# A change to a kernel

A Trainium2 kernel in Tile. Each change is traced through the code before it is run; then its result is given, and at the end why.

## The inputs

From the reference program:

~~~python
D_MODEL = 2048
BATCH = 1
SEQ = 256
DEPTH = 1
CHUNK = 64
Q_BLOCK = 128
D_MIX = D_MODEL
HGRN_WIDTH = D_MIX // 2
HGRN_DK = 128
HGRN_HEADS = HGRN_WIDTH // HGRN_DK
HGRN_DV = HGRN_WIDTH // HGRN_HEADS
FOX_WIDTH = D_MIX - HGRN_WIDTH
FOX_HEAD_DIM = 128
FOX_HEADS = FOX_WIDTH // FOX_HEAD_DIM
D_FF = ((8 * D_MODEL // 3 + 255) // 256) * 256
CONV_WIDTH = 3
EPS = 1e-6
FOX_GATE_BIAS_OFFSET = 2.0
IN_SIZES = (HGRN_HEADS * HGRN_DK, HGRN_HEADS * HGRN_DK, HGRN_WIDTH, HGRN_WIDTH,
            FOX_WIDTH, FOX_WIDTH, FOX_WIDTH, FOX_HEADS)
D_IN = sum(IN_SIZES)
DEPTH_2 = 2
N_MEM = 256
N_A_LAYERS = DEPTH_2 // 2
N_B_LAYERS = DEPTH_2 - N_A_LAYERS
HEAD_DIM = 128
MIX_WIDTH = D_MODEL
MEM_HEADS = 4
MEM_WIDTH = MEM_HEADS * HEAD_DIM
BRANCH_WIDTH = MIX_WIDTH - MEM_WIDTH
POOL_WINDOWS = (2, 4, 8, 16)
N_POOL_GROUPS = len(POOL_WINDOWS)
POOL_GROUP = BRANCH_WIDTH // N_POOL_GROUPS
MOBA_HEADS = BRANCH_WIDTH // HEAD_DIM
MOBA_BLOCK = 256
MOBA_TOPK = 3
Q_CHUNK = 64
def setup_inputs(seed=0):
    out = dict(first_inputs(seed))
    for name, value in second_inputs(seed + 1).items():
        if name != "x":
            out[name + "_2"] = value
    return out
def setup_inputs(seed=0):
    import zlib
    import numpy as np
    out = dict(_drawn_inputs(seed))
    spreads = {}
    factors = {'norm1_gain': 2.711,
     'hgrn_norm_gain': 6.517,
     'fox_gate_bias': 3.856,
     'norm2_gain': 4.063,
     'ffn_conv_b': 6.037,
     'final_norm_gain': 2.738,
     'mem_2': 3.74,
     'w_mem_kv_2': 3.602,
     'pool_scale_2': 8.0}
    for name, (base, spread) in spreads.items():
        noise = np.random.default_rng([zlib.crc32(name.encode()), seed]).standard_normal(out[name].shape)
        drawn = base * np.exp(spread * noise) if base else spread * noise
        out[name] = __import__('jax').numpy.asarray(drawn.astype(out[name].dtype))
    for name, factor in factors.items():
        out[name] = (out[name] * factor).astype(out[name].dtype)
    return out
~~~

## The kernel

This version passes the check below. Parts that the changes do not touch are left out, as marked.

~~~python
import math
from contextlib import ExitStack
import numpy as np
import concourse.bass as bass
import concourse.tile as tile
from concourse import mybir
from concourse._compat import with_exitstack
F32 = mybir.dt.float32
F32R = mybir.dt.float32r
U32 = mybir.dt.uint32
AF = mybir.ActivationFunctionType
OP = mybir.AluOpType
AX = mybir.AxisListType
PSUM = bass.MemoryType.PSUM
P = 128
S = 256
D = 2048
KT = D // P
EPS = 1e-6
LN_EPS = 1e-5
ALPHA = 4 ** 0.25
DH = 128
SCALE = DH ** -0.5
FB = 11
NEG = -1e30
WINDOWS = (2, 4, 8, 16)
PG = 384
C_IDENT, C_TRI, C_ONES = range(3)
X_CQ, X_C2, X_CK, X_TRI, X_IDENT, X_MASK = range(6)
COLS = {}
# ... lines 31 to 35 left out
NCOLS = _at
@with_exitstack
def block_kernel(ctx, tc, a, out):
# ... lines 39 to 41 left out
    WB, HB, LB, DS = 6, 3, 3, 2
    cpool = ctx.enter_context(tc.tile_pool(name="cpool", bufs=1))
    wpool = ctx.enter_context(tc.tile_pool(name="wpool", bufs=1))
    opool = ctx.enter_context(tc.tile_pool(name="opool", bufs=1))
    ps_acc = ctx.enter_context(tc.tile_pool(name="ps_acc", bufs=4, space=PSUM))
    ps_sc = ctx.enter_context(tc.tile_pool(name="ps_sc", bufs=2, space=PSUM))
    ps_tr = ctx.enter_context(tc.tile_pool(name="ps_tr", bufs=2, space=PSUM))
    def acc():
        return ps_acc.tile([P, 512], F32, tag="acc", name="acc")
    def sc():
        return ps_sc.tile([P, 512], F32, tag="sc", name="sc")
    def tr():
        return ps_tr.tile([P, 512], F32, tag="tr", name="tr")
    consts = cpool.tile([P, 3, P], F32, name="consts")
    cols = cpool.tile([P, NCOLS], F32, name="cols")
    keepr = cpool.tile([P, 2, P], F32R, name="keepr")
    sel = cpool.tile([16, 18], F32, name="sel")
    selr = cpool.tile([16, 16], F32R, name="selr")
    small = cpool.tile([P, 512], F32, name="small")
# ... lines 61 to 64 left out
    def tiny(w):
        o = n_small[0]
        n_small[0] += w
        assert n_small[0] <= 512
        return small[:, o:o + w]
    def col(name, i=0):
        o = COLS[name][0] + i
        return cols[:, o:o + 1]
    tasks = []
    OPS = {}
    CONC = 3
    clock = [0.0]
    class Task:
        def __init__(self, gen, name, delay):
            self.gen, self.name, self.done = gen, name, False
            self.ready = clock[0] + delay
        def step(self):
            try:
                d = next(self.gen)
                self.ready = clock[0] + (2 if d is None else d)
            except StopIteration:
                self.done = True
                tasks.remove(self)
    def advance(force=False):
        for t in tasks[:CONC]:
            if t.ready <= clock[0]:
                t.step()
                return
        if force and tasks:
            min(tasks[:CONC], key=lambda t: t.ready).step()
    def spawn(gen, name, delay=3):
        t = Task(gen, name, delay)
        tasks.append(t)
        return t
    forced = {}
    def finish(t):
        while not t.done:
            forced[t.name] = forced.get(t.name, 0) + 1
            clock[0] += 0.01
            advance(True)
    def drain():
        while tasks:
            forced["drain"] = forced.get("drain", 0) + 1
            clock[0] += 0.01
            advance(True)
    def operand(key):
        while key not in OPS:
            forced[key[0]] = forced.get(key[0], 0) + 1
            assert tasks, key
            clock[0] += 0.01
            advance(True)
        return OPS[key]
    steps = []
    def gemm(src, opname, kps, N, post, pre=None):
        n = len(kps)
        cell = {}
        for i, kp in enumerate(kps):
            ap, kk = src(kp)
            steps.append(dict(ap=ap, kk=kk, N=N, op=(opname, kp), first=i == 0, last=i == n - 1, cell=cell,
                              post=post, pre=pre if i == 0 else None))
    def load(s, parts=False):
        w = wpool.tile([P, 2, 512], F32, tag="w", name="w", bufs=WB)
        s["w"] = w
        for j in range(2 if parts else 1):
            js = slice(j, j + 1) if parts else slice(0, s["kk"])
            nc.sync.dma_start(w[:, js, :s["N"]], s["ap"][:, js, :])
    def split(s, parts=False):
        kk, N = s["kk"], s["N"]
        wh = wpool.tile([P, 2, 512], F32R, tag="wh", name="wh", bufs=HB)
        wl = wpool.tile([P, 2, 512], F32R, tag="wl", name="wl", bufs=LB)
        for js in [slice(j, j + 1) for j in range(kk)] if parts else [slice(0, kk)]:
            w, h, l = (x[:, js, :N] for x in (s["w"], wh, wl))
            act.activation(h, w, AF.Copy)
            dve.tensor_tensor(out=l, in0=w, in1=h.bitcast(F32), op=OP.subtract)
        s["wh"], s["wl"] = wh, wl
    def products(s):
# ... lines 141 to 156 left out
        if s["last"]:
            s["post"](cell["ps"])
    def tiles_of(arr, n):
        return lambda kp: (arr[n, kp], 2)
    def new_pair(tag, bufs):
        h = opool.tile([P, 2, S], F32R, tag=tag + "h", name=tag + "h", bufs=bufs)
        l = opool.tile([P, 2, S], F32R, tag=tag + "l", name=tag + "l", bufs=bufs)
        return h, l
    def split_scaled(h, l, src, scale):
        act.activation(h, src, AF.Identity, scale=scale)
        dve.scalar_tensor_tensor(out=l, in0=src, scalar=scale, in1=h.bitcast(F32), op0=OP.mult, op1=OP.subtract)
    def split_plain(h, l, src):
        act.activation(h, src, AF.Copy)
        dve.tensor_tensor(out=l, in0=src, in1=h.bitcast(F32), op=OP.subtract)
    def rsqrt(y, v, w):
        t = tiny(w)
        act.activation(t, v, AF.Sqrt)
        yield 1
        dve.reciprocal(y, t)
        dve.tensor_tensor(out=t, in0=y, in1=y, op=OP.mult)
        dve.tensor_tensor(out=t, in0=t, in1=v, op=OP.mult)
        dve.tensor_scalar(t, t, -0.5, 1.5, OP.mult, OP.add)
        dve.tensor_tensor(out=y, in0=y, in1=t, op=OP.mult)
    def transposes(src_of, n):
        ps = tr()
        for i in range(n):
            pe.transpose(ps[:, i * P:(i + 1) * P], src_of(i), ident)
        return ps
    def bcast_row(dst, src):
        nc.sync.dma_start(dst, src.partition_broadcast(P))
    p1 = ExitStack()
    s1 = p1.enter_context(tc.tile_pool(name="s1", bufs=1))
    NRING = 26
    def s2(dt=F32):
        return s1.tile([P, 512], dt, tag="s2", name="s2", bufs=NRING)
    ostore = s1.tile([P, 2, 1024], F32, name="ostore")
    kf = s1.tile([P, 2, 1032], F32, name="kf")
    attn = [s1.tile([P, 4, P], F32, name=f"attn{i}") for i in range(2)]
    foxb = s1.tile([P, 8], F32, name="foxb")
    constr = s1.tile([P, 4, P], F32R, name="constr")
    hmask = s1.tile([P, 4, P], U32, name="hmask")
    lbc = s1.tile([P, 6, 8], F32, name="lbc")
    cT = s1.tile([16, S], F32R, name="cT")
    rs1 = tiny(2)
    rsq1 = tiny(2)
    H1 = {}
    def rms_scale(ss, y, yq=None):
        v = tiny(2)
        dve.tensor_scalar(v, ss, 1.0 / D, EPS, OP.mult, OP.add)
        yield from rsqrt(y, v, 2)
        if yq is not None:
            dve.tensor_scalar(yq, y, SCALE, 0.0, OP.mult, OP.add)
    def prologue_norm():
        sq = tiny(8)
        xs = []
        for i in range(8):
            xs.append(s2())
            nc.sync.dma_start(xs[i], a["x"][i % 2 * P:(i % 2 + 1) * P, i // 2 * 512:(i // 2 + 1) * 512])
        nc.sync.dma_start(hmask, a["hmask"])
        xc = [s2(), s2()]
        nc.sync.dma_start(xc[0], a["constx"][:, :4 * P])
        nc.sync.dma_start(xc[1][:, :2 * P], a["constx"][:, 4 * P:])
        nc.sync.dma_start(sel, a["sel"])
        nc.sync.dma_start(foxb, a["foxb"].partition_broadcast(P))
        yield 6
        for i in range(8):
            act.activation(xs[i], xs[i], AF.Square, accum_out=sq[:, i % 2 * 4 + i // 2:i % 2 * 4 + i // 2 + 1])
            yield 1
        yield 2
        ss = tiny(2)
        dve.tensor_reduce(out=ss, in_=sq.rearrange("p (t c) -> p t c", t=2), axis=AX.X, op=OP.add)
        dve.tensor_copy(selr, sel[:, :16])
        dve.tensor_copy(constr, xc[0].rearrange("p (i j) -> p i j", j=P))
        dve.tensor_copy(keepr, xc[1][:, :2 * P].rearrange("p (i j) -> p i j", j=P))
        yield from rms_scale(ss, rs1, rsq1)
    def prologue_lb():
        o = COLS["lb"][0]
        l0, l1 = cols[:, o:o + 8], cols[:, o + 8:o + 16]
        m, e0, e1, r = (lbc[:, i, :] for i in range(4))
        dve.tensor_tensor(out=m, in0=l0, in1=l1, op=OP.max)
        dve.tensor_tensor(out=e0, in0=l0, in1=m, op=OP.subtract)
        dve.tensor_tensor(out=e1, in0=l1, in1=m, op=OP.subtract)
        act.activation(lbc[:, 1:3, :], lbc[:, 1:3, :], AF.Exp)
        yield
        dve.tensor_tensor(out=r, in0=e0, in1=e1, op=OP.add)
        dve.reciprocal(r, r)
        dve.tensor_tensor(out=lbc[:, 4, :], in0=e0, in1=r, op=OP.mult)
    def hgrn_gates(hf):
        st = H1[hf]
        lbb, omb = s2(), s2()
        ps = tr()
        for h in range(4):
            pe.matmul(ps[:, h * P:(h + 1) * P], lbc[:, 4, 4 * hf + h:4 * hf + h + 1].to_broadcast([P, P]), ident,
                      start=True, stop=True)
        act.activation(lbb, ps, AF.Copy)
        dve.tensor_scalar(omb, ps, -1.0, 1.0, OP.mult, OP.add)
        st["k"] = []
        yield 3
        for t in range(2):
            f, k = st["sg"][t], s2()
            dve.tensor_tensor(out=f, in0=f, in1=omb, op=OP.mult)
            dve.tensor_tensor(out=f, in0=f, in1=lbb, op=OP.add)
            dve.tensor_scalar(k, f, -1.0, 1.0, OP.mult, OP.add)
            st["k"].append(k)
            yield 3
        for t in range(2):
            act.activation(st["sg"][t], st["sg"][t], AF.Ln)
            yield 2
        st["lh"] = []
        for t in range(2):
            lh, ll = s2(F32R), s2(F32R)
            split_plain(lh, ll, st["sg"][t])
            st["lh"].append((lh, ll))
        yield 3
        st["eq"], st["k2"], st["k1"], st["e3"] = [], [], [], []
        def sums(c, t):
            ps = tr()
            pe.matmul(ps, constr[:, c, :], st["lh"][t][0], start=True, stop=False)
            pe.matmul(ps, constr[:, c, :], st["lh"][t][1], start=False, stop=True)
            return ps
        for t in range(2):
            k = st["k"][t]
            eq, e2, en, e3 = s2(), s2(), s2(), s2()
            ps = sums(X_CQ, t)
            act.activation(eq, ps, AF.Exp)
            act.activation(en[:64], ps[:64], AF.Exp, scale=-1.0)
            yield 2
            ps = sums(X_C2, t)
            act.activation(e2, ps, AF.Exp)
            dve.tensor_tensor(out=en[:64], in0=en[:64], in1=k[:64], op=OP.mult)
            yield 2
            dve.tensor_tensor(out=e2, in0=e2, in1=k, op=OP.mult)
            ps = sums(X_CK if t == 0 else X_TRI, t)
            act.activation(e3, ps, AF.Exp)
            yield 2
            if t == 0:
                dve.tensor_tensor(out=e3, in0=e3, in1=k, op=OP.mult)
            st["eq"].append(eq)
            st["k2"].append(e2)
            st["k1"].append(en)
            st["e3"].append(e3)
    def hgrn_f_post(hf):
        def post(ps):
            st = H1[hf] = {"sg": [s2(), s2()]}
            for t in range(2):
                act.activation(st["sg"][t], ps[t], AF.Sigmoid, scale=rs1[:, t:t + 1])
            st["gates"] = spawn(hgrn_gates(hf), "gates")
        return post
    def hgrn_q_post(hf):
        def post(ps):
            st = H1[hf]
            finish(st["gates"])
            dve.scalar_tensor_tensor(out=st["e3"][1], in0=ps[1], scalar=rsq1[:, 1:2], in1=st["e3"][1],
                                     op0=OP.mult, op1=OP.mult)
            for t in range(2):
                dve.scalar_tensor_tensor(out=st["eq"][t], in0=ps[t], scalar=rsq1[:, t:t + 1], in1=st["eq"][t],
                                         op0=OP.mult, op1=OP.mult)
            st["attn"] = spawn(hgrn_attn(hf), "hattn")
        return post
    def hgrn_attn(hf):
        st = H1[hf]
        hs = lambda x, i: x[:, i * P:(i + 1) * P]
        ps = transposes(lambda i: hs(st["e3"][1], i), 4)
# ... lines 320 to 323 left out
        for t in range(2):
# ... lines 325 to 343 left out
            A = attn[t]
# ... lines 345 to 347 left out
            yield
    def hgrn_i_post(hf):
        def post(ps):
            st = H1[hf]
            st["v"] = [s2(), s2()]
            for t in range(2):
                act.activation(st["v"][t], ps[t], AF.Copy, scale=rs1[:, t:t + 1])
            finish(st["attn"])
            st["o"] = spawn(hgrn_o(hf), "ho")
        return post
    def hgrn_o(hf):
        st = H1[hf]
        hs = lambda x, i: x[:, i * P:(i + 1) * P]
        v = st["v"]
        ps = tr()
# ... lines 363 to 369 left out
        sq = s2()
# ... lines 371 to 389 left out
        yield
    def hgrn_g_post(hf):
        def post(ps):
            st = H1[hf]
            sl = [s2(), s2()]
            for t in range(2):
                act.activation(sl[t], ps[t], AF.Silu, scale=rs1[:, t:t + 1])
            finish(st["o"])
            spawn(hgrn_mix(hf, sl), "hmix")
        return post
    def hgrn_mix(hf, sl):
        ot = ostore[:, :, hf * 512:(hf + 1) * 512]
        for t in range(2):
            dve.tensor_tensor(out=sl[t], in0=sl[t], in1=ot[:, t, :], op=OP.mult)
        yield 3
        for hp in range(2):
            ps = transposes(lambda i: sl[i % 2][:, (2 * hp + i // 2) * P:(2 * hp + i // 2 + 1) * P], 4)
            h, l = new_pair("B", 8)
            split_scaled(h, l, ps.rearrange("p (j s) -> p j s", j=2), col("hg"))
            OPS["mix", 2 * hf + hp] = (h, l)
            yield
    fox = {}
    held = [0]
    def fox_k_post(n):
        def post(ps):
            for t in range(2):
                act.activation(kf[:, t, n * 344:(n + 1) * 344], ps[t][:, :344], AF.Copy, scale=rs1[:, t:t + 1])
            if n == 2:
                fox["gate"] = spawn(fox_gate(), "fgate")
                fox["k"] = spawn(fox_k(), "fk")
        return post
    def fox_gate():
        w = s2().rearrange("p (i j) -> p i j", j=16)
        z, m, b, e, c = (w[:, i, :].rearrange("p (t h) -> p t h", t=2) for i in range(5))
        dve.tensor_tensor(out=z, in0=kf[:, :, 1024:1032], in1=foxb.unsqueeze(1).to_broadcast([P, 2, 8]), op=OP.add)
        dve.tensor_scalar(m, z, 0.0, 0.0, OP.min, OP.add)
        dve.tensor_scalar(b, z, 0.0, 0.0, OP.max, OP.add)
        dve.tensor_tensor(out=e, in0=m, in1=b, op=OP.subtract)
        act.activation(e, e, AF.Exp)
        yield
        act.activation(e, e, AF.Ln, bias=consts[:, C_ONES, 0:1])
        dve.tensor_tensor(out=m, in0=m, in1=e, op=OP.subtract)
        yield
        ps = tr()
        pe.matmul(ps[:, 0:8], consts[:, C_TRI, :], m[:, 0, :], start=True, stop=True)
        pe.matmul(ps[:, 8:16], consts[:, C_TRI, :], m[:, 1, :], start=True, stop=False)
# ... lines 436 to 438 left out
        chl = s1.tile([P, 2, 2, 8], F32R, name="chl")
        c3 = cs.rearrange("p (t h) -> p t h", t=2)
        dve.tensor_copy(chl[:, :, 0, :], c3)
        dve.tensor_tensor(out=chl[:, :, 1, :], in0=c3, in1=chl[:, :, 0, :].bitcast(F32), op=OP.subtract)
        yield
        ps = tr()
        for t in range(2):
            pe.transpose(ps[:16, t * P:(t + 1) * P], chl[:, t].bitcast(F32).rearrange("p i h -> p (i h)"), ident)
        dve.tensor_copy(cT, ps[:16, :S])
        yield
    def fox_k():
        fox["kT"] = []
        for hp in range(4):
            ps = transposes(lambda i: kf[:, i % 2, (2 * hp + i // 2) * P:(2 * hp + i // 2 + 1) * P], 4)
            kT = s2()
            (act.copy if hp % 2 else dve.tensor_copy)(kT, ps)
            fox["kT"].append(kT)
            yield
    def fox_v_post(n):
        def post(ps):
            fox["v", n] = [s2(), s2()]
            for t in range(2):
                act.activation(fox["v", n][t], ps[t], AF.Copy, scale=rs1[:, t:t + 1])
        return post
    def fox_q_post(n):
        def post(ps):
            q = [s2(), s2()]
            for t in range(2):
                act.activation(q[t], ps[t], AF.Copy, scale=rsq1[:, t:t + 1])
            finish(fox["gate"])
            finish(fox["k"])
            for hp in range(2):
                spawn(fox_heads(n, hp, q), "fox")
        return post
    def fox_heads(n, hp, q):
        pr = 2 * n + hp
        kT, v = fox["kT"][pr], fox["v", n]
        ps = transposes(lambda i: q[i % 2][:, (2 * hp + i // 2) * P:(2 * hp + i // 2 + 1) * P], 4)
# ... lines 477 to 479 left out
        pp = [s1.tile([P, 384], F32, tag="pp", name="pp", bufs=4) for _ in range(2)]
# ... lines 481 to 510 left out
                lo, hi = t * P, (2 * t + 1) * P
                dve.tensor_scalar(pp[j][:, lo:hi], pp[j][:, lo:hi], sm[:, 2 * j + t:2 * j + t + 1], 0.0, OP.mult,
                                  OP.add)
        yield
        pT = []
        for j in range(2):
            ps = transposes(lambda i: pp[j][:, i * P:(i + 1) * P], 3)
            pt = s1.tile([P, 384], F32, tag="pT", name="pT", bufs=4)
            (act.copy if j else dve.tensor_copy)(pt, ps[:, :384])
            pT.append(pt)
            yield
        ps = tr()
# ... lines 523 to 530 left out
    ALLK = list(range(8))
    wa = a["wa"]
    for hf in range(2):
# ... lines 534 to 542 left out
    for hf in range(2):
        gemm(tiles_of(wa, 6 + hf), "x", ALLK, 512, hgrn_g_post(hf))
    R = {}
    rs2, rs3 = tiny(2), tiny(2)
    def norm_chunk(n, sq, tag, key, gain, scratch):
        resid = R["resid"]
        for t in range(2):
            act.activation(scratch(), resid[:, t, n * 512:(n + 1) * 512], AF.Square,
                           accum_out=sq[:, t * 4 + n:t * 4 + n + 1])
        for kp in range(2):
            ps = transposes(lambda i: resid[:, i % 2, (4 * n + 2 * kp + i // 2) * P:(4 * n + 2 * kp + i // 2 + 1) * P],
                            4)
            h, l = new_pair(tag, 8)
            for j in range(2):
                split_scaled(h[:, j, :], l[:, j, :], ps[:, j * S:(j + 1) * S], col(gain, 4 * n + 2 * kp + j))
            OPS[key, 2 * n + kp] = (h, l)
            yield
    def norm_end(sq, rs):
        ss = tiny(2)
        dve.tensor_reduce(out=ss, in_=sq.rearrange("p (t c) -> p t c", t=2), axis=AX.X, op=OP.add)
        yield from rms_scale(ss, rs)
    sq2, sq3 = tiny(8), tiny(8)
    def open_ffn():
        drain()
        p1.close()
        R["rst"] = ExitStack()
        R["rpool"] = R["rst"].enter_context(tc.tile_pool(name="rpool", bufs=1))
        R["resid"] = R["rpool"].tile([P, 2, D], F32, name="resid")
        for t in range(2):
            nc.gpsimd.dma_start(R["resid"][:, t, :], a["x"][t * P:(t + 1) * P, :])
        R["ffn"] = ExitStack()
        R["fp"] = R["ffn"].enter_context(tc.tile_pool(name="fp", bufs=1))
        R["pad"] = [R["fp"].tile([P, 4, S + 2], F32, name=f"pad{i}") for i in range(2)]
        for p in R["pad"]:
            dve.memset(p[:, :, 0:2], 0.0)
    def add_resid(n, ps):
        for t in range(2):
            r = R["resid"][:, t, n * 512:(n + 1) * 512]
            dve.tensor_tensor(out=r, in0=r, in1=ps[t], op=OP.add)
    def ffn_scratch():
        return R["rpool"].tile([P, 512], F32, tag="junk", name="junk", bufs=2)
    def wout_post(n):
        def post(ps):
            if n == 0:
                open_ffn()
            add_resid(n, ps)
            spawn(norm_chunk(n, sq2, "A", "x2", "g2", ffn_scratch), "norm2")
            if n == 3:
                R["rs2"] = spawn(norm_end(sq2, rs2), "rs2")
        return post
    for n in range(4):
        gemm(tiles_of(a["wo"], n), "mix", [4, 5, 6, 7, 0, 1, 2, 3], 512, wout_post(n))
    F = {}
    def ffn_gate_post(b):
        def post(ps):
            finish(R["rs2"])
            ga = [R["fp"].tile([P, 512], F32, tag="ga", name="ga", bufs=2) for _ in range(2)]
            for t in range(2):
                act.activation(ga[t], ps[t], AF.Copy, scale=rs2[:, t:t + 1])
            F["sg"] = []
            F["conv"] = spawn(ffn_conv(b, ga), "conv")
        return post
    def ffn_conv(b, ga):
        pad = R["pad"][b % 2]
        sgs = F["sg"]
        for fp_ in range(2):
# ... lines 609 to 611 left out
            sg = R["fp"].tile([P, 2, S], F32, tag="sg", name="sg", bufs=3)
# ... lines 613 to 625 left out
    def ffn_up_post(b):
        def post(ps):
            finish(F["conv"])
            up = [R["fp"].tile([P, 512], F32, tag="up", name="up", bufs=2) for _ in range(2)]
            for t in range(2):
                act.activation(up[t], ps[t], AF.Copy, scale=rs2[:, t:t + 1])
            spawn(ffn_g(b, up, F["sg"]), "ffng")
        return post
    def ffn_g(b, up, sgs):
        for fp_ in range(2):
            ps = transposes(lambda i: up[i % 2][:, (2 * fp_ + i // 2) * P:(2 * fp_ + i // 2 + 1) * P], 4)
            sg = sgs[fp_]
            dve.tensor_tensor(out=sg, in0=ps.rearrange("p (j s) -> p j s", j=2), in1=sg, op=OP.mult)
            yield 2
            h, l = new_pair("B", 8)
            split_plain(h, l, sg)
            OPS["ff", 2 * b + fp_] = (h, l)
            yield
    def down(b):
        for n in range(4):
            def post(ps, n=n):
                add_resid(n, ps)
                if b == FB - 1:
                    spawn(norm_chunk(n, sq3, "A", "x3", "fg", ffn_scratch), "norm3")
                    if n == 3:
                        R["rs3"] = spawn(norm_end(sq3, rs3), "rs3")
            gemm(tiles_of(a["wd"], n), "ff", [2 * b, 2 * b + 1], 512, post,
                 (lambda: open_second()) if b == FB - 1 and n == 0 else None)
    for b in range(FB):
        gemm(tiles_of(a["wg"], b), "x2", ALLK, 512, ffn_gate_post(b))
        gemm(tiles_of(a["wu"], b), "x2", ALLK, 512, ffn_up_post(b))
        if b:
            down(b - 1)
    down(FB - 1)
    B2 = {"st": ExitStack()}
    def t2(tag, bufs, w=512, dt=F32):
        return B2["p"].tile([P, w], dt, tag=tag, name=tag, bufs=bufs)
    def rows2(tag, bufs, w=512):
        return [t2(tag, bufs, w) for _ in range(2)]
    def evac(ps, dst, scale=None, func=AF.Copy, N=512):
        for t in range(2):
            if scale is None:
                act.activation(dst[t], ps[t][:, :N], func)
            else:
                act.activation(dst[t], ps[t][:, :N], func, scale=scale[:, t:t + 1])
    def mem_operand(tag, key):
        for kp in range(8):
            while key == "mem0" and kp >= 6 and "rs3" not in R:
                yield
            mt = t2("bc", 2).rearrange("p (j s) -> p j s", j=2)
            nc.sync.dma_start(mt, a["memT"][:, 2 * kp:2 * kp + 2, :])
            yield 6
            h, l = new_pair(tag, 8)
            split_plain(h, l, mt)
            OPS[key, kp] = (h, l)
            yield
    def heads_T(src, dst, n):
        for hp in range(n):
            ps = transposes(lambda i: src[i % 2][:, (2 * hp + i // 2) * P:(2 * hp + i // 2 + 1) * P], 4)
            (act.copy if hp % 2 else dve.tensor_copy)(dst(hp), ps)
            yield
    def attention_head(qT, kT, v, causal, dst, gate):
        nk = [1, 2] if causal else [2, 2]
        off = [0, nk[0] * P]
        W = (nk[0] + nk[1]) * P
# ... lines 691 to 694 left out
        ps = sc()
        mx, sm = (B2["p"].tile([P, 2], F32, tag=n, name=n, bufs=4) for n in ("mx", "sm"))
# ... lines 697 to 716 left out
        ps = transposes(lambda i: pp[:, off[order[i][0]] + order[i][1] * P:off[order[i][0]] + (order[i][1] + 1) * P],
                        len(order))
# ... lines 719 to 721 left out
        ps = tr()
# ... lines 723 to 735 left out
    def memk_post(ps):
        km = rows2("tok", 4)
        evac(ps, km)
        B2["mkT"] = mkT = [t2("mkT", 2) for _ in range(2)]
        B2["mk"] = spawn(heads_T(km, lambda hp: mkT[hp], 2), "mkT")
    def memv_post(ps):
        B2["mv"] = rows2("mv", 2)
        evac(ps, B2["mv"])
    def memq_post(rs):
        def post(ps):
            q = rows2("tok", 4)
            evac(ps, q, rs)
            mo, mkT, mv = rows2("memo", 2), B2["mkT"], B2["mv"]
            finish(B2["mk"])
            def task():
                qT = t2("qT", 2, 1024)
                yield from heads_T(q, lambda hp: qT[:, hp * 512:(hp + 1) * 512], 2)
                hs = []
                for h in range(4):
                    sl = slice(h * P, (h + 1) * P)
                    hs.append(spawn(attention_head(qT[:, h * S:(h + 1) * S], mkT[h // 2][:, h % 2 * S:(h % 2 + 1) * S],
                                                   lambda kb, sl=sl: mv[kb][:, sl], False,
                                                   lambda t, sl=sl: mo[t][:, sl], None), "mhead"))
                B2["mheads"] = hs
            B2["memo"] = mo
            B2["mtask"] = spawn(task(), "memq")
        return post
    def gatem_post(key, tag, rs):
        def post(ps):
            gm = rows2("tok", 4)
            evac(ps, gm, rs, AF.Silu)
            finish(B2["mtask"])
            for t in B2["mheads"]:
                finish(t)
            mo = B2["memo"]
            def task():
                for t in range(2):
                    dve.tensor_tensor(out=gm[t], in0=gm[t], in1=mo[t], op=OP.mult)
                yield 3
                for hp in range(2):
                    ps = transposes(lambda i: gm[i % 2][:, (2 * hp + i // 2) * P:(2 * hp + i // 2 + 1) * P], 4)
                    h, l = new_pair(tag, 8)
                    split_plain(h, l, ps.rearrange("p (j s) -> p j s", j=2))
                    OPS[key, 6 + hp] = (h, l)
                    yield
            spawn(task(), "gatem")
        return post
    def gateb_post(n, tag, rs):
        def post(ps):
            if n == 0:
                B2["gb"] = []
            g = [x.bitcast(F32).rearrange("p j s -> p (j s)") for x in new_pair(tag, 8)]
            B2["gb"].append(g)
            evac(ps, g, rs, AF.Silu)
        return post
    def open_second():
        drain()
        assert ("ff", 2 * FB - 1) in OPS
        R["ffn"].close()
        B2["p"] = B2["st"].enter_context(tc.tile_pool(name="p20", bufs=1))
        B2["pm"] = B2["p"].tile([P, 4, 384], F32, name="pm")
        nc.gpsimd.dma_start(B2["pm"], a["pm"])
        spawn(mem_operand("B", "mem0"), "mem0")
    def branch_post(g):
        def post(ps):
            u = rows2("u", 4, PG)
            evac(ps, u, rs3, N=PG)
            spawn(pooling(g, u), "pool")
        return post
    def pooling(g, u):
        pm = B2["pm"]
        h, l = (B2["p"].tile([P, 3, S], F32R, tag="po" + s, name="po" + s, bufs=2) for s in "hl")
        for i, w in ((0, 2), (2, 1)):
            ps = tr()
            for j in range(w):
                c = slice((i + j) * P, (i + j + 1) * P)
                pe.matmul(ps[:, j * S:(j + 1) * S], u[0][:, c], pm[:, g, :S], start=True, stop=False)
                pe.matmul(ps[:, j * S + P:(j + 1) * S], u[1][:, c], pm[:, g, S:], start=False, stop=True)
            split_plain(h[:, i:i + w, :], l[:, i:i + w, :], ps[:, :w * S].rearrange("p (j s) -> p j s", j=w))
            OPS["pool", (g, i // 2)] = (h[:, i:i + w, :], l[:, i:i + w, :])
            yield
    def poolw_post(g):
        def post(ps):
            gb = B2["gb"]
            at = 0
            while at < PG:
                c = g * PG + at
                w = min(PG - at, 512 - c % 512)
                for t in range(2):
                    x = gb[c // 512][t][:, c % 512:c % 512 + w]
                    dve.tensor_tensor(out=x, in0=ps[t][:, at:at + w], in1=x, op=OP.mult)
                at += w
            spawn(pool_mix([[0], [1, 2], [3], [4, 5]][g], gb), "pmix")
        return post
    def pool_mix(kps, gb):
        for kp in kps:
            n, o = kp // 2, kp % 2 * S
            ps = transposes(lambda i: gb[n][i % 2][:, o + i // 2 * P:o + (i // 2 + 1) * P], 4)
            h, l = new_pair("B", 8)
            for j in range(2):
                split_scaled(h[:, j, :], l[:, j, :], ps[:, j * S:(j + 1) * S], col("psc", 2 * kp + j))
            OPS["mix0", kp] = (h, l)
            yield
    def residual0():
        resid = R["resid"]
        for n in range(4):
            sl = slice(n * 512, (n + 1) * 512)
            b = t2("bc", 2)
            bcast_row(b, a["fgr"][:, sl])
            yield 6
            for t in range(2):
                dve.scalar_tensor_tensor(out=resid[:, t, sl], in0=resid[:, t, sl], scalar=rs3[:, t:t + 1], in1=b,
                                         op0=OP.mult, op1=OP.mult)
            yield
    def deepnorm_chunk(n, ps, stats):
        resid = R["resid"]
        for t in range(2):
            r = resid[:, t, n * 512:(n + 1) * 512]
            dve.scalar_tensor_tensor(out=r, in0=r, scalar=ALPHA, in1=ps[t], op0=OP.mult, op1=OP.add)
            dve.bn_stats(out=stats[:, t, n, :], in_=r)
    def ln_stats(stats, mv, rstd):
        for t in range(2):
            dve.bn_aggr(out=mv[:, t, :], in_=stats[:, t, :, :])
        v = tiny(2)
        dve.tensor_scalar(v, mv[:, :, 1], LN_EPS, 0.0, OP.add, OP.add)
        yield from rsqrt(rstd, v, 2)
    def layernorm0():
# ... lines 863 to 866 left out
        for n in range(4):
# ... lines 868 to 871 left out
            for kp in range(2):
                f = 4 * n + 2 * kp
                ps = transposes(lambda i: resid[:, i % 2, (f + i // 2) * P:(f + i // 2 + 1) * P], 4)
                tmp = R["rpool"].tile([P, 512], F32, tag="junk", name="junk", bufs=2)
                for j in range(2):
                    dve.tensor_scalar(tmp[:, j * S:(j + 1) * S], ps[:, j * S:(j + 1) * S], col("lg", f + j),
                                      col("lbias", f + j), OP.mult, OP.add)
                h, l = new_pair("B", 8)
                split_plain(h, l, tmp.rearrange("p (j s) -> p j s", j=2))
                OPS["h1", 2 * n + kp] = (h, l)
                yield
        for n in range(4):
            sl = slice(n * 512, (n + 1) * 512)
            for name, op in (("lgr", OP.mult), ("lbr", OP.add)):
                b = t2("bc", 2)
                bcast_row(b, a[name][0:1, sl])
                yield 6
                for t in range(2):
                    dve.tensor_tensor(out=resid[:, t, sl], in0=resid[:, t, sl], in1=b, op=op)
                    yield 2
    def wout0_pre():
        B2["stats0"] = tiny(48).rearrange("p (t n s) -> p t n s", t=2, n=4)
        spawn(mem_operand("A", "mem1"), "mem1")
    def wout0_post(n):
        def post(ps):
            deepnorm_chunk(n, ps, B2["stats0"])
            if n == 3:
                drain()
                B2["st"].close()
                B2["p"] = B2["st"].enter_context(tc.tile_pool(name="p21", bufs=1))
                spawn(layernorm0(), "ln0", 5)
        return post
    def layer0_start():
        B2["res0"] = spawn(residual0(), "res0")
    gemm(tiles_of(a["wmk"], 0), "mem0", ALLK, 512, memk_post, layer0_start)
    gemm(tiles_of(a["wmk"], 1), "mem0", ALLK, 512, memv_post)
    for n in range(3):
        gemm(tiles_of(a["wi0"], n), "x3", ALLK, 512, gateb_post(n, "B", rs3))
    def branch(g):
        gemm(tiles_of(a["wbr"], g), "x3", ALLK, PG, branch_post(g))
    def pool_map(g):
        gemm(lambda kp: (a["pw"][kp[0], :, 2 * kp[1]:min(2 * kp[1] + 2, 3), :], 2 - kp[1]), "pool", [(g, 0), (g, 1)],
             PG, poolw_post(g))
    branch(0)
# ... lines 916 to 920 left out
    pool_map(2)
    gemm(tiles_of(a["wi0"], 3), "x3", ALLK, 512, memq_post(rs3))
    pool_map(3)
    gemm(tiles_of(a["wi0"], 4), "x3", ALLK, 512, gatem_post("mix0", "B", rs3))
    for n in range(4):
        gemm(tiles_of(a["wo2"], n), "mix0", ALLK, 512, wout0_post(n), wout0_pre if n == 0 else None)
    def sk_post(n):
        def post(ps):
            tok = rows2("tok", 4)
            evac(ps, tok)
            if n == 0:
                B2["kT"] = [t2("kT", 6) for _ in range(6)]
            kT = B2["kT"]
            spawn(heads_T(tok, lambda hp: kT[2 * n + hp], 2), "kT")
        return post
    def sv_post(n):
        def post(ps):
            if n == 0:
                B2["v"] = [rows2("v", 6) for _ in range(3)]
            evac(ps, B2["v"][n])
        return post
    def mq_post(n):
        def post(ps):
            q = rows2("tok", 4)
            evac(ps, q)
            gb, kT, v = B2["gb"][n], B2["kT"], B2["v"][n]
            def task():
                qT = t2("qT", 2, 1024)
                yield from heads_T(q, lambda hp: qT[:, hp * 512:(hp + 1) * 512], 2)
                hs = []
                for h in range(4):
                    sl = slice(h * P, (h + 1) * P)
                    k = kT[2 * n + h // 2][:, h % 2 * S:(h % 2 + 1) * S]
                    hs.append(spawn(attention_head(qT[:, h * S:(h + 1) * S], k, lambda kb, sl=sl: v[kb][:, sl], True,
                                                   lambda t, sl=sl: gb[t][:, sl], lambda t, sl=sl: gb[t][:, sl]),
                                    "head"))
                spawn(moba_mix(n, hs, gb), "mmix")
            spawn(task(), "mq")
        return post
    def moba_mix(n, hs, gb):
        for hp in range(2):
            while not (hs[2 * hp].done and hs[2 * hp + 1].done):
                yield
            ps = transposes(lambda i: gb[i % 2][:, (2 * hp + i // 2) * P:(2 * hp + i // 2 + 1) * P], 4)
            h, l = new_pair("A", 8)
            split_plain(h, l, ps.rearrange("p (j s) -> p j s", j=2))
            OPS["mix1", 2 * n + hp] = (h, l)
            yield
    def wout1_pre():
        drain()
        B2["stats1"] = tiny(48).rearrange("p (t n s) -> p t n s", t=2, n=4)
        B2["g1"] = [t2("kT", 6) for _ in range(4)]
        for n in range(4):
            bcast_row(B2["g1"][n], a["lgr"][1:2, n * 512:(n + 1) * 512])
        B2["gbr"] = []
        B2["nm5"] = cpool.tile([P, 2, 5], F32R, name="nm5")
# ... lines 977 to 986 left out
    def wout1_post(n):
        def post(ps):
            resid = R["resid"]
            deepnorm_chunk(n, ps, B2["stats1"])
            for t in range(2):
                r = resid[:, t, n * 512:(n + 1) * 512]
                (dve if n < 3 else pool).tensor_tensor(out=r, in0=r, in1=B2["g1"][n], op=OP.mult)
            if n == 2:
                act.activation(tiny(1), consts[:, C_ONES, 0:1], AF.Sqrt)
            if n == 3:
                mv, rstd = tiny(4).rearrange("p (t m) -> p t m", t=2), tiny(2)
                nm = tiny(2)
                for _ in ln_stats(B2["stats1"], mv, rstd):
                    pass
                dve.scalar_tensor_tensor(out=nm, in0=mv[:, :, 0], scalar=-1.0, in1=rstd, op0=OP.mult, op1=OP.mult)
                nm5 = B2["nm5"]
                dve.tensor_copy(nm5[:, :, 0:2], nm.unsqueeze(2).to_broadcast([P, 2, 2]))
                dve.tensor_tensor(out=nm5[:, :, 2], in0=nm, in1=nm5[:, :, 0].bitcast(F32), op=OP.subtract)
                pt = tr()
                for t in range(2):
                    pe.transpose(pt[:5, t * P:(t + 1) * P], nm5[:, t, :].bitcast(F32), ident)
                nmT = t2("pT", 2, dt=F32R)[:5, :S]
                dve.tensor_copy(nmT, pt[:5, :S])
                banks = [acc, acc, sc, sc, tr, tr, acc, acc]
                for i in range(4):
                    sl = slice(i * 512, (i + 1) * 512)
                    for t in range(2):
                        r = resid[:, t, sl]
                        w = banks[2 * i + t]()
                        pe.matmul(w, nmT[:, t * P:(t + 1) * P], B2["gbr"][i], start=True, stop=True)
                        dve.scalar_tensor_tensor(out=r, in0=r, scalar=rstd[:, t:t + 1], in1=w, op0=OP.mult,
                                                 op1=OP.add)
                        nc.sync.dma_start(out[t * P:(t + 1) * P, sl], r)
        return post
    gemm(tiles_of(a["wmk"], 2), "mem1", ALLK, 512, memk_post)
    gemm(tiles_of(a["wmk"], 3), "mem1", ALLK, 512, memv_post)
    for n in range(3):
        gemm(tiles_of(a["wkv"], n), "h1", ALLK, 512, sk_post(n))
    for n in range(3):
        gemm(tiles_of(a["wkv"], 3 + n), "h1", ALLK, 512, sv_post(n))
    for n in range(3):
        gemm(tiles_of(a["wi1"], 3 + n), "h1", ALLK, 512, gateb_post(n, "A", None))
    gemm(tiles_of(a["wi1"], 0), "h1", ALLK, 512, mq_post(0))
    gemm(tiles_of(a["wi1"], 6), "h1", ALLK, 512, memq_post(None))
    gemm(tiles_of(a["wi1"], 1), "h1", ALLK, 512, mq_post(1))
    gemm(tiles_of(a["wi1"], 2), "h1", ALLK, 512, mq_post(2))
    gemm(tiles_of(a["wi1"], 7), "h1", ALLK, 512, gatem_post("mix1", "A", None))
    for n in range(4):
        gemm(tiles_of(a["wo2"], 4 + n), "mix1", ALLK, 512, wout1_post(n), wout1_pre if n == 0 else None)
    xts = {}
    def load_xt(kp):
        xts[kp] = s2().rearrange("p (j s) -> p j s", j=2)
        nc.sync.dma_start(xts[kp], a["xT"][:, 2 * kp:2 * kp + 2, :])
    def x_pair(kp):
        h, l = new_pair("A", 8)
        for j in range(2):
            split_scaled(h[:, j, :], l[:, j, :], xts[kp][:, j, :], col("g1", 2 * kp + j))
        OPS["x", kp] = (h, l)
    def x_operand():
        for kp in range(2, 8):
            x_pair(kp)
            yield 3
    dve.memset(attn[0], 0.0)
    ps = tr()
    for _ in range(6):
        pe.matmul(ps, attn[0][:, 0, :], attn[0].rearrange("p h c -> p (h c)"), start=True, stop=True)
    nc.sync.dma_start(cols, a["cols"])
    for kp in range(WB):
        load_xt(kp)
        load(steps[kp], kp == 0)
    for kp in range(WB, 8):
# ... lines 1058 to 1061 left out
    x_pair(1)
    dve.memset(attn[1], 0.0)
    spawn(x_operand(), "xop", 0)
    spawn(prologue_norm(), "pnorm", 12)
    spawn(prologue_lb(), "plb", 16)
    n_load, n_split = WB, 1
    for i, s in enumerate(steps):
        while n_split <= min(i + DS, len(steps) - 1):
            while n_load <= min(n_split + WB - 1, len(steps) - 1):
                load(steps[n_load])
                n_load += 1
# ... lines 1073 to 1079 left out
def tiles(w, n):
    k, m = w.shape
    return np.ascontiguousarray(w.reshape(k // 256, 2, P, m // n, n).transpose(3, 0, 2, 1, 4))
def columns(v):
    return v.reshape(-1, P).T
# ... lines 1085 to 1113 left out
def kernel(**inputs):
# ... lines 1115 to 1134 left out
        "wi0": tiles(w2[0][:, 1536:], 512),
        "wi1": tiles(w2[1], 512),
# ... lines 1137 to 1152 left out
    aps = {k[3:]: nc.dram_tensor(k, x.shape, mybir.dt.from_np(x.dtype), kind="ExternalInput").ap()
           for k, x in arrays.items()}
    out = nc.dram_tensor("out_0_dram", (S, D), F32, kind="ExternalOutput").ap()
# ... lines 1156 to 1160 left out
~~~

## The check

Each version is built for the chip and then run in the instruction-level simulator with its race detector on. The run must end, and the outputs must be finite and agree with the reference within bounds. A version can fail by a data race, a semaphore race, a deadlock, NaN or inf, wrong values, a read of memory that it has not written, or a refusal by the build. The simulator fills memory that was never written with NaN and refuses most reads of bytes that still belong to an earlier tile. Tile gives a tile its slot at its first write; tiles of one tag take their slots in the order in which the code first writes them, while other ready work may be reordered; a deadlock over slots is found when the kernel is built.

## Change 1, to the kernel above

~~~diff
--- before.py
+++ after.py
@@ -165,9 +165,9 @@
     def split_scaled(h, l, src, scale):
         act.activation(h, src, AF.Identity, scale=scale)
         dve.scalar_tensor_tensor(out=l, in0=src, scalar=scale, in1=h.bitcast(F32), op0=OP.mult, op1=OP.subtract)
-    def split_plain(h, l, src):
+    def split_plain(h, l, src, eng=None):
         act.activation(h, src, AF.Copy)
-        dve.tensor_tensor(out=l, in0=src, in1=h.bitcast(F32), op=OP.subtract)
+        (eng or dve).tensor_tensor(out=l, in0=src, in1=h.bitcast(F32), op=OP.subtract)
     def rsqrt(y, v, w):
         t = tiny(w)
         act.activation(t, v, AF.Sqrt)
@@ -218,10 +218,10 @@
         nc.sync.dma_start(xc[1][:, :2 * P], a["constx"][:, 4 * P:])
         nc.sync.dma_start(sel, a["sel"])
         nc.sync.dma_start(foxb, a["foxb"].partition_broadcast(P))
-        yield 6
+        yield 16
         for i in range(8):
             act.activation(xs[i], xs[i], AF.Square, accum_out=sq[:, i % 2 * 4 + i // 2:i % 2 * 4 + i // 2 + 1])
-            yield 1
+            yield 2
         yield 2
         ss = tiny(2)
         dve.tensor_reduce(out=ss, in_=sq.rearrange("p (t c) -> p t c", t=2), axis=AX.X, op=OP.add)
@@ -241,8 +241,14 @@
         dve.tensor_tensor(out=r, in0=e0, in1=e1, op=OP.add)
         dve.reciprocal(r, r)
         dve.tensor_tensor(out=lbc[:, 4, :], in0=e0, in1=r, op=OP.mult)
-    def hgrn_gates(hf):
+    def hgrn_gates(hf, acc):
         st = H1[hf]
+        while not (H1["norm"].done and H1["lb"].done):
+            yield 1
+        st["sg"] = [s2(), s2()]
+        for t in range(2):
+            act.activation(st["sg"][t], acc[t], AF.Sigmoid, scale=rs1[:, t:t + 1])
+        yield 2
         lbb, omb = s2(), s2()
         ps = tr()
         for h in range(4):
@@ -267,6 +273,7 @@
             lh, ll = s2(F32R), s2(F32R)
             split_plain(lh, ll, st["sg"][t])
             st["lh"].append((lh, ll))
+            yield 2
         yield 3
         st["eq"], st["k2"], st["k1"], st["e3"] = [], [], [], []
         def sums(c, t):
@@ -280,11 +287,11 @@
             ps = sums(X_CQ, t)
             act.activation(eq, ps, AF.Exp)
             act.activation(en[:64], ps[:64], AF.Exp, scale=-1.0)
-            yield 2
+            yield 4
             ps = sums(X_C2, t)
             act.activation(e2, ps, AF.Exp)
             dve.tensor_tensor(out=en[:64], in0=en[:64], in1=k[:64], op=OP.mult)
-            yield 2
+            yield 3
             dve.tensor_tensor(out=e2, in0=e2, in1=k, op=OP.mult)
             ps = sums(X_CK if t == 0 else X_TRI, t)
             act.activation(e3, ps, AF.Exp)
@@ -297,10 +304,10 @@
             st["e3"].append(e3)
     def hgrn_f_post(hf):
         def post(ps):
-            st = H1[hf] = {"sg": [s2(), s2()]}
-            for t in range(2):
-                act.activation(st["sg"][t], ps[t], AF.Sigmoid, scale=rs1[:, t:t + 1])
-            st["gates"] = spawn(hgrn_gates(hf), "gates")
+            H1[hf] = {}
+            H1[hf]["gates"] = spawn(hgrn_gates(hf, ps), "gates", 0)
+            if hf:
+                advance()
         return post
     def hgrn_q_post(hf):
         def post(ps):
@@ -428,8 +435,9 @@
         act.activation(e, e, AF.Exp)
         yield
         act.activation(e, e, AF.Ln, bias=consts[:, C_ONES, 0:1])
+        yield 2
         dve.tensor_tensor(out=m, in0=m, in1=e, op=OP.subtract)
-        yield
+        yield 3
         ps = tr()
         pe.matmul(ps[:, 0:8], consts[:, C_TRI, :], m[:, 0, :], start=True, stop=True)
         pe.matmul(ps[:, 8:16], consts[:, C_TRI, :], m[:, 1, :], start=True, stop=False)
@@ -440,7 +448,7 @@
         c3 = cs.rearrange("p (t h) -> p t h", t=2)
         dve.tensor_copy(chl[:, :, 0, :], c3)
         dve.tensor_tensor(out=chl[:, :, 1, :], in0=c3, in1=chl[:, :, 0, :].bitcast(F32), op=OP.subtract)
-        yield
+        yield 4
         ps = tr()
         for t in range(2):
             pe.transpose(ps[:16, t * P:(t + 1) * P], chl[:, t].bitcast(F32).rearrange("p i h -> p (i h)"), ident)
@@ -511,7 +519,7 @@
                 lo, hi = t * P, (2 * t + 1) * P
                 dve.tensor_scalar(pp[j][:, lo:hi], pp[j][:, lo:hi], sm[:, 2 * j + t:2 * j + t + 1], 0.0, OP.mult,
                                   OP.add)
-        yield
+        yield 4
         pT = []
         for j in range(2):
             ps = transposes(lambda i: pp[j][:, i * P:(i + 1) * P], 3)
@@ -586,7 +594,7 @@
             if n == 0:
                 open_ffn()
             add_resid(n, ps)
-            spawn(norm_chunk(n, sq2, "A", "x2", "g2", ffn_scratch), "norm2")
+            spawn(norm_chunk(n, sq2, "A", "x2", "g2", ffn_scratch), "norm2", 5)
             if n == 3:
                 R["rs2"] = spawn(norm_end(sq2, rs2), "rs2")
         return post
@@ -642,15 +650,20 @@
             OPS["ff", 2 * b + fp_] = (h, l)
             yield
     def down(b):
+        def pre():
+            if b == FB - 2:
+                spawn(mem_operand("A", "mem0"), "mem0", 6)
+            if b == FB - 1:
+                open_second()
         for n in range(4):
             def post(ps, n=n):
                 add_resid(n, ps)
                 if b == FB - 1:
-                    spawn(norm_chunk(n, sq3, "A", "x3", "fg", ffn_scratch), "norm3")
+                    spawn(norm_chunk(n, sq3, "B", "x3", "fg", ffn_scratch), "norm3", 5)
                     if n == 3:
                         R["rs3"] = spawn(norm_end(sq3, rs3), "rs3")
             gemm(tiles_of(a["wd"], n), "ff", [2 * b, 2 * b + 1], 512, post,
-                 (lambda: open_second()) if b == FB - 1 and n == 0 else None)
+                 pre if n == 0 else None)
     for b in range(FB):
         gemm(tiles_of(a["wg"], b), "x2", ALLK, 512, ffn_gate_post(b))
         gemm(tiles_of(a["wu"], b), "x2", ALLK, 512, ffn_up_post(b))
@@ -670,13 +683,11 @@
                 act.activation(dst[t], ps[t][:, :N], func, scale=scale[:, t:t + 1])
     def mem_operand(tag, key):
         for kp in range(8):
-            while key == "mem0" and kp >= 6 and "rs3" not in R:
-                yield
-            mt = t2("bc", 2).rearrange("p (j s) -> p j s", j=2)
+            mt = R["rpool"].tile([P, 512], F32, tag="mt", name="mt", bufs=2).rearrange("p (j s) -> p j s", j=2)
             nc.sync.dma_start(mt, a["memT"][:, 2 * kp:2 * kp + 2, :])
             yield 6
             h, l = new_pair(tag, 8)
-            split_plain(h, l, mt)
+            split_plain(h, l, mt, pool)
             OPS[key, kp] = (h, l)
             yield
     def heads_T(src, dst, n):
@@ -795,7 +806,6 @@
         B2["p"] = B2["st"].enter_context(tc.tile_pool(name="p20", bufs=1))
         B2["pm"] = B2["p"].tile([P, 4, 384], F32, name="pm")
         nc.gpsimd.dma_start(B2["pm"], a["pm"])
-        spawn(mem_operand("B", "mem0"), "mem0")
     def branch_post(g):
         def post(ps):
             u = rows2("u", 4, PG)
@@ -831,7 +841,7 @@
         for kp in kps:
             n, o = kp // 2, kp % 2 * S
             ps = transposes(lambda i: gb[n][i % 2][:, o + i // 2 * P:o + (i // 2 + 1) * P], 4)
-            h, l = new_pair("B", 8)
+            h, l = new_pair("A", 8)
             for j in range(2):
                 split_scaled(h[:, j, :], l[:, j, :], ps[:, j * S:(j + 1) * S], col("psc", 2 * kp + j))
             OPS["mix0", kp] = (h, l)
@@ -876,7 +886,7 @@
                 for j in range(2):
                     dve.tensor_scalar(tmp[:, j * S:(j + 1) * S], ps[:, j * S:(j + 1) * S], col("lg", f + j),
                                       col("lbias", f + j), OP.mult, OP.add)
-                h, l = new_pair("B", 8)
+                h, l = new_pair("A", 8)
                 split_plain(h, l, tmp.rearrange("p (j s) -> p j s", j=2))
                 OPS["h1", 2 * n + kp] = (h, l)
                 yield
@@ -891,7 +901,7 @@
                     yield 2
     def wout0_pre():
         B2["stats0"] = tiny(48).rearrange("p (t n s) -> p t n s", t=2, n=4)
-        spawn(mem_operand("A", "mem1"), "mem1")
+        spawn(mem_operand("B", "mem1"), "mem1")
     def wout0_post(n):
         def post(ps):
             deepnorm_chunk(n, ps, B2["stats0"])
@@ -906,7 +916,7 @@
     gemm(tiles_of(a["wmk"], 0), "mem0", ALLK, 512, memk_post, layer0_start)
     gemm(tiles_of(a["wmk"], 1), "mem0", ALLK, 512, memv_post)
     for n in range(3):
-        gemm(tiles_of(a["wi0"], n), "x3", ALLK, 512, gateb_post(n, "B", rs3))
+        gemm(tiles_of(a["wi0"], n), "x3", ALLK, 512, gateb_post(n, "A", rs3))
     def branch(g):
         gemm(tiles_of(a["wbr"], g), "x3", ALLK, PG, branch_post(g))
     def pool_map(g):
@@ -921,7 +931,7 @@
     pool_map(2)
     gemm(tiles_of(a["wi0"], 3), "x3", ALLK, 512, memq_post(rs3))
     pool_map(3)
-    gemm(tiles_of(a["wi0"], 4), "x3", ALLK, 512, gatem_post("mix0", "B", rs3))
+    gemm(tiles_of(a["wi0"], 4), "x3", ALLK, 512, gatem_post("mix0", "A", rs3))
     for n in range(4):
         gemm(tiles_of(a["wo2"], n), "mix0", ALLK, 512, wout0_post(n), wout0_pre if n == 0 else None)
     def sk_post(n):
@@ -962,7 +972,7 @@
             while not (hs[2 * hp].done and hs[2 * hp + 1].done):
                 yield
             ps = transposes(lambda i: gb[i % 2][:, (2 * hp + i // 2) * P:(2 * hp + i // 2 + 1) * P], 4)
-            h, l = new_pair("A", 8)
+            h, l = new_pair("B", 8)
             split_plain(h, l, ps.rearrange("p (j s) -> p j s", j=2))
             OPS["mix1", 2 * n + hp] = (h, l)
             yield
@@ -1025,12 +1035,12 @@
     for n in range(3):
         gemm(tiles_of(a["wkv"], 3 + n), "h1", ALLK, 512, sv_post(n))
     for n in range(3):
-        gemm(tiles_of(a["wi1"], 3 + n), "h1", ALLK, 512, gateb_post(n, "A", None))
+        gemm(tiles_of(a["wi1"], 3 + n), "h1", ALLK, 512, gateb_post(n, "B", None))
     gemm(tiles_of(a["wi1"], 0), "h1", ALLK, 512, mq_post(0))
     gemm(tiles_of(a["wi1"], 6), "h1", ALLK, 512, memq_post(None))
     gemm(tiles_of(a["wi1"], 1), "h1", ALLK, 512, mq_post(1))
     gemm(tiles_of(a["wi1"], 2), "h1", ALLK, 512, mq_post(2))
-    gemm(tiles_of(a["wi1"], 7), "h1", ALLK, 512, gatem_post("mix1", "A", None))
+    gemm(tiles_of(a["wi1"], 7), "h1", ALLK, 512, gatem_post("mix1", "B", None))
     for n in range(4):
         gemm(tiles_of(a["wo2"], 4 + n), "mix1", ALLK, 512, wout1_post(n), wout1_pre if n == 0 else None)
     xts = {}
@@ -1048,7 +1058,7 @@
             yield 3
     dve.memset(attn[0], 0.0)
     ps = tr()
-    for _ in range(6):
+    for _ in range(4):
         pe.matmul(ps, attn[0][:, 0, :], attn[0].rearrange("p h c -> p (h c)"), start=True, stop=True)
     nc.sync.dma_start(cols, a["cols"])
     for kp in range(WB):
@@ -1062,8 +1072,8 @@
     x_pair(1)
     dve.memset(attn[1], 0.0)
     spawn(x_operand(), "xop", 0)
-    spawn(prologue_norm(), "pnorm", 12)
-    spawn(prologue_lb(), "plb", 16)
+    H1["norm"] = spawn(prologue_norm(), "pnorm", 8)
+    H1["lb"] = spawn(prologue_lb(), "plb", 24)
     n_load, n_split = WB, 1
     for i, s in enumerate(steps):
         while n_split <= min(i + DS, len(steps) - 1):
~~~

### Trace

1. The hunks, in order.
- `split_plain` gains `eng`; `mem_operand` passes `pool`.
- `prologue_norm`: longer yields; writes `rs1`, `rsq1`.
- `hgrn_gates` takes `acc`, spins on `H1["norm"]` and `H1["lb"]`, and now holds the Sigmoid from `acc[t]` into two `s2` tiles.
- Yield lengths in `hgrn_gates`; `hgrn_f_post` spawns at delay 0, with `advance()` for `hf` = 1.
- Yield lengths in `fox_gate`, `fox_heads`; delay 5 on `norm2`.
- `down`: `pre` spawns `mem0` at b = 9 on tag A; `x3` moves to tag B.
- `mem_operand`: the `rs3` guard is removed; `mt` comes from `rpool`, tag `mt`, 2 slots.
- `open_second` loses its spawn.
- Tags swapped: `mix0`, `h1`, layer-0 gates to A; `mem1`, `mix1`, layer-1 gates to B.
- Four warm-up matmuls; prologue delays 8 and 24.

2. GpSimd legality. `pool` is already used in `wout1_post`. The new instruction reads `mt` and `h.bitcast(F32)` and writes `l`, all SBUF, so the PSUM ban is met. `l` is F32R; the Trainium skill does not say whether GpSimd may write that dtype. `h` is written by `act.activation` one line earlier, `mt` by the DMA before `yield 6`. GpSimd's queue neighbours are the `resid` loads in `open_ffn`, the `pm` DMA and the later multiplies, on different bytes. The dtype question stays open as a possible refusal.

3. Tag A through the FFN. `x2` fills the 8 slots (tiles 0-7). Gemm order at the end: gate(10), up(10), down(9), down(10). `pre` of down(9) spawns `mem0`, so its `new_pair("A", 8)` for kp = 0, 4, 7 follows the last `x2` matmul of up(10) in code. Each slot's readers precede its next writer. The removed guard protected `ff` pairs on B, and `mem0` no longer uses B.

4. Tag B there. `ff` pairs 0-21 are created two per b. down(9) reads 18, 19; down(10) reads 20, 21 in all four n. With `ff` 14-21 as the last eight tiles, `x3` pair 0 reuses the slot of 14, pair 5 that of 19, pairs 6 and 7 those of 20 and 21. Pairs 6 and 7 come from `norm_chunk(3, ...)`, spawned in the post of n = 3, after the last matmul on `ff` 21. No cycle forms.

5. Tag A in layer 0. `mem0` (8 tiles) is read by the two `wmk` gemms. Then three gate pairs, six `pool_mix` pairs, two `gatem` pairs. Sequence: gb0-2, mix 0-4 fill eight; mix 5 takes gb0's slot, mix 6 and 7 those of gb1 and gb2. gb0 is last read by `pool_mix` kp 0, 1; gb1 by kp 2, 3; gb2 by kp 4, 5, which runs after `poolw_post(3)` and is spawned before the `gatem` task. Eight `mix0` pairs are live at `wo2`, exactly 8 slots. `h1` follows `drain()` after the last `mix0` gemm.

6. Tag B afterwards. `x3` is last read by `wi0` gemm 4; `wout0_pre` spawns `mem1` after it. `mem1` is read by `wmk` 2, 3, then three gates and eight `mix1` pairs follow. mix 0-4 fill the ring; mix 5 takes gb0's slot, freed after `moba_mix(0)`; mix 6, 7 take gb1 and gb2. Every writer comes after the old tile's readers or is independent of them.

7. `mt` in `rpool`. `rpool` opens in `open_ffn` and is not closed by `R["ffn"].close()` or `B2["st"].close()`. Growth is 2 × 2048 = 4096 bytes per partition, from the FFN on. The total cannot be formed with the hidden tiles.

8. Deferred Sigmoid and the acc ring. `ps_acc` has 4 slots, two per gemm (`ps[0]`, `ps[1]`). The f gemm for hf = 0 holds two; the gemm after next needs them again. If the gates task still spins then, PE's matmul precedes in code the ACT read that frees its slot. `H1["lb"]` is ready at clock 24 and done about two steps later. `products` and lines 534-542 and 1073-1079 (gemm order, clock rate) are left out, so the rate is not printed. The old delays 12 and 16 give a bound instead, worked in step 9.

9. Who writes `rs1` before its first read? `prologue_norm` writes it in `rsqrt`, after its last `yield 1`. Old schedule: 12 + 6 + 8×1 + 2 + 1 = clock 29 at the earliest. The old `hgrn_f_post(0)` read `rs1` unguarded at the end of the first 8-step gemm, and passed, if that gemm is first. So either the first gemm ends at clock 29 or later (about 3.6 or more per step), or line 534 onward holds a finish. New schedule: 8 + 16 + 8×2 + 2 + 1 = clock 43 at the earliest.

10. With 8 steps ending near clock T ≥ 29, the second gemm ends near 2T ≥ 58, past 43. The gates task for hf = 0 spins from T to about 43-50, then issues the Sigmoid before the third gemm starts near 58. The second gemm uses the other two acc slots. That closes step 8 under a uniform clock. The unguarded `rs1` reads in `hgrn_i_post`, `fox_k_post` and `fox_v_post` run at 2T or later, after the write; `hgrn_q_post` calls `finish(st["gates"])` before reading `rsq1`. The new spin would have no purpose unless f(0) ended before clock 43, which agrees with T between 29 and 43.

11. Can the spin starve? `advance` steps the first ready task among `tasks[:3]`. The list is xop, pnorm, plb, gates in order; gates stands behind the tasks it awaits, and those win when ready. Under `finish`, the clock rises 0.01 per trip and the forced step picks the smallest `ready`; gates sets `ready` = clock + 1 each time, so it may be chosen repeatedly until clock + 1 passes the others' `ready`. The clock rises each trip, so this terminates.

12. hf = 1. `advance()` steps the first ready task, not necessarily gates(1), and only among three. The Sigmoid may lag, but the following gemm gives eight steps of `advance` calls before the acc pair is wanted. `lbc[:, 4]` is now guarded by `H1["lb"].done`, and `constr` by `H1["norm"].done`.

13. The `s2` ring, 26 slots. The number of allocations is unchanged; the order shifts. The `xs` tiles (8), `xc` (2) and `xts` (8) total 18, and `xc` is copied out just before `rms_scale`, ahead of the `sg` allocation. For hf = 0 the `sg` tiles now always follow the release of `xs`. Interleaving with later posts depends on hidden gemm order; no printed line forces a 27th live tile.

14. Warm-up: four matmuls, each `start=True, stop=True`, on zeroed `attn[0]`; the result is unread.

15. Weighing. No fault is certain on the printed lines. Possible ones, by first meeting: a refusal for the F32R GpSimd write or the extra 4096 bytes; a slot deadlock on acc or `s2`; an unwritten `rs1` read. The riskiest new access is the Sigmoid reading `acc[t]` with `rs1`, closed by `while not (H1["norm"].done and H1["lb"].done)`. The forecast is a pass, with moderate confidence.

Verdict before the run: it passes the check (chance of passing: 62 in 100).

### Result

The version read memory that it had not written, or went out of bounds.

~~~text
RuntimeError: Attempt to read data for sbuf tensor small_80 (id: 11) accessed memory that's partially uninitialized
~~~

## Trying a fix

The message names `small_80`, the tile that `tiny` cuts up, and says that part of a read there was unwritten; it names no columns. The likely reader is `norm_end`. In `wout_post(3)` the change spawns `norm_chunk` with delay 5, while `norm_end` keeps the default 3. Both are spawned at one clock c, so with earlier chunks done `advance` finds only `rs2` ready at c + 3. Its `tensor_reduce` then reads all eight columns of `sq2`, but the two Squares of n = 3, which write columns 3 and 7, come in the first step of `norm_chunk(3)`, at c + 5 or later. `down` has the same slip with `sq3` and `rs3`. The repair must put `norm_end` behind the first steps of all chunks. Equal delays do so, because list order settles the tie, and the later start stays.

~~~diff
--- before.py
+++ after.py
@@ -597,5 +597,5 @@
             spawn(norm_chunk(n, sq2, "A", "x2", "g2", ffn_scratch), "norm2", 5)
             if n == 3:
-                R["rs2"] = spawn(norm_end(sq2, rs2), "rs2")
+                R["rs2"] = spawn(norm_end(sq2, rs2), "rs2", 5)
         return post
     for n in range(4):
@@ -662,5 +662,5 @@
                     spawn(norm_chunk(n, sq3, "B", "x3", "fg", ffn_scratch), "norm3", 5)
                     if n == 3:
-                        R["rs3"] = spawn(norm_end(sq3, rs3), "rs3")
+                        R["rs3"] = spawn(norm_end(sq3, rs3), "rs3", 5)
             gemm(tiles_of(a["wd"], n), "ff", [2 * b, 2 * b + 1], 512, post,
                  pre if n == 0 else None)
~~~

Each chunk now has a first `ready` no later than that of `norm_end` and stands before it in `tasks`, so both `advance` and its forced `min` take all Squares first. `ffn_gate_post` still finishes `rs2`; `rs3` stands before `res0`, whose read follows `yield 6`. No tile or byte is added. The failing version was built, so a build refusal is unlikely. An unguarded `rs1` read, resting on left-out gemm order, remains the main risk. Chance of passing: 88 in 100.

The patched version passed the check.

The pass confirms that equal delays remove the unwritten read; it does not say which of `sq2` and `sq3` raised it, since both hunks ran together, and the patched version was not run on a chip. The lines that raise `clock[0]` in the main loop are left out, so the moment at which `norm_end` overtook the chunk cannot be counted from the printed code; the cause rests on the delays and on the pass of a patch that changes nothing else. This cures the fault: all the Squares are traced before the reduce. It gives up only the earlier start of `norm_end`, two clock units. The order still rests on list position and equal delays, with no `.done` test.

## Why change 1 failed

The deciding rule comes from the code: `advance` steps the first ready task among `tasks[:CONC]`, or, when forced, the one with the smallest `ready`. Before the change both delays were 3, so list order put the chunk first, and its first step issues both Squares before any yield.

A chip would be harmed (not run): `rs2` (or `rs3`, if the fault is met in `down`) would be formed from stale bytes in two of the eight partial sums.

The trace in hindsight. Step 1 recorded "delay 5 on `norm2`" and omitted the same delay on `norm3`. No later step returned to either, so the delay was treated as harmless timing. Step 4 visited `norm_chunk(3, ...)` only for slots on tag B.

Step 11 held the deciding rule but applied it only to the gates task. The printed `def spawn(gen, name, delay=3)` and the unchanged spawn of `norm_end` just below the edited line let the reader be stepped before the writer, with no `finish` or `.done` test between them.

The clock sums of step 9 (29 and 43) and the slot counts of steps 4-6 recount correctly. But step 9 was wrong to call those sums the earliest clocks: a forced `advance`, called from `operand` or `finish`, steps a task before its `ready`, so the bound on T that step 10 uses does not follow from them. Step 15 aimed its suspicion of an unwritten read at `rs1`. Its list of possible faults left out `sq2` and `sq3`, and its forecast of a pass was wrong. The patched version keeps the `rs1` lines, the GpSimd F32R write and the `mt` tiles; they built and passed in the simulator, which settles nothing about the chip.

To carry over. Where generator tasks are ordered by spawn delay, a changed delay can change the order in which instructions are traced. For each one, compare the task's ready time and place in the list with those of every task reading its output, and look for a `finish` or `.done` test between them.
